# A change to a kernel

A Trainium2 kernel in raw Bass. Each change is traced through the code before it is run; then its result is given, and at the end why.

## The inputs

From the reference program:

~~~python
D_MODEL = 2048
BATCH = 1
SEQ = 128
DEPTH = 1
DEC_BATCH = 1
DEC_SEQ = 256
PAST_LEN = 128
GRID_W = 64
HEAD_DIM = 128
Q_BLOCK = 128
EPS = 1e-6
ROPE_THETA = 10000.0
DA_HEADS = 4
DA_DH = HEAD_DIM // 2
LRU_WIDTH = 512
LRU_BLOCKS = 4
LRU_BS = LRU_WIDTH // LRU_BLOCKS
LRU_C = 8.0
CONV_W = 4
CONV_LEFT = 2
NA_HEADS = 4
NA_ROWS = 8
NA_COLS = 16
GQA_Q_HEADS = 4
GQA_KV_HEADS = 2
IN_SPLITS = (DA_HEADS * HEAD_DIM, DA_HEADS * HEAD_DIM, DA_HEADS * HEAD_DIM,
             LRU_WIDTH, LRU_WIDTH,
             NA_HEADS * HEAD_DIM, NA_HEADS * HEAD_DIM, NA_HEADS * HEAD_DIM,
             GQA_Q_HEADS * HEAD_DIM, GQA_KV_HEADS * HEAD_DIM, GQA_KV_HEADS * HEAD_DIM)
IN_WIDTH = sum(IN_SPLITS)
MIX_WIDTH = DA_HEADS * HEAD_DIM + LRU_WIDTH + NA_HEADS * HEAD_DIM + GQA_Q_HEADS * HEAD_DIM
FFN_HIDDEN = ((8 * D_MODEL // 3 + 255) // 256) * 256
kernel_name = "hybrid_diffusion_parallel_heads_step"
~~~

The reference program's inputs, by name, type and shape:

~~~text
x_prompt: float32 [1, 128, 2048]
x_sample: float32 [1, 256, 2048]
cache_diff_kv: float32 [1, 1, 2, 128, 4, 128]
state_rglru: float32 [1, 1, 2, 512]
cache_na_kv: float32 [1, 1, 2, 128, 4, 128]
cache_gqa_kv: float32 [1, 1, 2, 128, 2, 128]
c: float32 [1, 2048]
c_ctx: float32 [2048]
w_mod: float32 [1, 2048, 12288]
b_mod: float32 [1, 12288]
norm_g: float32 [1, 4, 2048]
w_in: float32 [1, 2048, 5120]
diff_lambda_w: float32 [1, 4, 64]
lru_conv_w: float32 [1, 4, 512]
lru_conv_b: float32 [1, 512]
lru_gate_w: float32 [1, 2, 2, 4, 128, 128]
lru_gate_b: float32 [1, 2, 2, 512]
lru_lambda: float32 [1, 2, 512]
na_rpb: float32 [1, 4, 15, 31]
gqa_qk_g: float32 [1, 2, 128]
w_out: float32 [1, 2048, 2048]
w_ffn_in: float32 [1, 2048, 11264]
w_ffn_out: float32 [1, 5632, 2048]
~~~

## The kernel

This version passes the check below. Parts that the changes do not touch are left out, as marked.

~~~python
from contextlib import ExitStack
import numpy as np
import concourse.bass as bass
from concourse import mybir
F32 = mybir.dt.float32
F32R = mybir.dt.float32r
ALU = mybir.AluOpType
ACT = mybir.ActivationFunctionType
AX_X = mybir.AxisListType.X
P = 128
D = 2048
CTX, LAT = 128, 256
TB = (CTX + LAT) // P
T = CTX + LAT
KD = D // P
NC = 512
KG = 4
HD = 128
IN_W = 5120
IN_N = IN_W // NC
FFN = 5632
FFN_N = FFN // NC
FK = FFN // P
# ... lines 24 to 26 left out
GRID_W = 64
BX, DQ, BG, DK, DV, AQ, AK, AV, CQ, CK, CV = 0, 512, 1024, 1536, 1792, 2048, 2560, 3072, 3584, 4096, 4608
IN_BLOCKS = [3, 8, 4, 9, 0, 1, 2, 5, 6, 7]
RAW = 6
RING = 2
HK = KG // 2
KH = KD // 2
KG2 = FK // KG
EARLY = 4
IN_STEPS = IN_N * KG
# ... lines 37 to 43 stand in the diff
    if s < IN_STEPS:
        return ("in",) + in_step(s)
    if s < STEPS:
# ... lines 47 to 65 stand in the diff
N_TILES = len(PLAN)
TILE = {key: t for t, key in enumerate(PLAN)}
GEMM_NO, MOD_NO = {}, {}
# ... lines 69 to 75 stand in the diff
UNITS = [(kind, h, tb) for kind, h in HEADS for tb in range(TB)]
NU = len(UNITS)
# ... lines 78 to 85 left out
    for hd, (kind, h) in enumerate(HEADS):
# ... lines 87 to 90 left out
        for tb in range(TB):
# ... lines 92 to 115 left out
K_SLOT = [0, 0, 1, 1] + [hd % 2 for hd in range(4, 12)]
# ... lines 117 to 119 left out
NA_OFF = 3
NA_RHO = 7
PADW = 48 + 31 + 48
# ... lines 123 to 128 stand in the diff
    RW0 = X0 + TB * D * 4
    HI0 = RW0 + RAW * KG * NC * 4
    H0 = HI0 + RING * KG * NC * 4
    U0 = H0 + 2 * KD * T * 4
    P0 = U0 + FK * T * 4
    def at(name, shape, off, dt=F32):
        return nc.alloc_sbuf_tensor_at(name, shape, dt, offset=base + off)
    x_sb = at("x_sb", [P, TB, D], X0)
    xT = at("xT", [P, KD, T], X0)
# ... lines 138 to 156 left out
    raw = at("raw", [P, RAW, KG, NC], RW0)
    whi = at("whi", [P, 2 * RING, HK * NC], HI0, F32R)
    wlo = at("wlo", [P, 2 * RAW, HK * NC], RW0, F32R)
    h_hi = at("h_hi", [P, KD, T], H0, F32R)
    h_lo = at("h_lo", [P, KD, T], H0 + KD * T * 4, F32R)
    j_hi = [at(f"j_hi{s}", [P, KG, T], H0 + s * 12288, F32R) for s in range(2)]
    j_lo = [at(f"j_lo{s}", [P, KG, T], H0 + s * 12288 + 6144, F32R) for s in range(2)]
    y2 = at("y2", [P, TB, D], H0 + KD * T * 4)
    ppad = at("ppad", [GRID_W, 4 * NA_RHO, PADW], H0 + 34816)
    sq = at("sq", [P, KD, T], U0)
    xnT = at("xnT", [P, KD, T], U0 + 12288)
    ysq = at("ysq", [P, 4 * TB, NC], U0 + 12288)
# ... lines 169 to 174 stand in the diff
    rows2 = at("rows2", [P, P], U0 + 57856)
    silu = at("silu", [P, 2, 2, KD], U0 + 58368)
    U = at("U", [P, IN_N, TB, NC], U0)
    pool_t = at("pool_t", [P, 768], U0 + 61440)
    gw = at("gw", [P, 4, P], U0 + 64512)
# ... lines 180 to 185 stand in the diff
    pc2 = at("pc2", [P, P], P0 + 1536)
    modc = at("modc", [P, 96, 2], P0 + 2048)
    stat = at("stat", [P, 2 * KD + 30], P0 + 2816)
    modrow = at("modrow", [P, NC], P0 + 3072)
    diag = at("diag", [P, KG, P], P0 + 3072)
# ... lines 191 to 198 left out
    hb, sp4 = small("hb", 16), small("sp4", 8)
# ... lines 200 to 204 left out
    spt = small("spt", 32)
    NG, CW, CB, GB, LL, ST = 0, 64, 80, 84, 100, 108
    with ExitStack() as ctx:
        ps = [ctx.enter_context(nc.psum_tensor(f"ps{b}", [P, NC], F32)) for b in range(8)]
        sem = lambda name: ctx.enter_context(nc.semaphore(name))
        raw_in = [sem(f"raw_in{s}") for s in range(RAW)]
        w_hi, w_lo, w_used, m_used = sem("w_hi"), sem("w_lo"), sem("w_used"), sem("m_used")
        par_in, par2_in, x_in, tab_in = sem("par_in"), sem("par2_in"), sem("x_in"), sem("tab_in")
        xp_zero = sem("xp_zero")
        sp_a, sp_e = sem("sp_a"), sem("sp_e")
        par_t, par_cp = sem("par_t"), sem("par_cp")
# ... lines 216 to 222 stand in the diff
        l_setup, gw_in = sem("l_setup"), sem("gw_in")
        l_tr, l_xp, l_xc = sem("l_tr"), sem("l_xp"), sem("l_xc")
        l_gate, l_tanh, l_q, l_a, l_tq = sem("l_gate"), sem("l_tanh"), sem("l_q"), sem("l_a"), sem("l_tq")
        l_s, l_mu = sem("l_s"), sem("l_mu")
        l_g1, l_g2, l_gg, l_y = sem("l_g1"), sem("l_g2"), sem("l_gg"), sem("l_y")
        dch, pch = sem("dch"), sem("pch")
# ... lines 229 to 234 left out
        t_ps, t_cp, pv_ps, o_ev = sem("t_ps"), sem("t_cp"), sem("pv_ps"), sem("o_ev")
        rc_ok, ss_ok, ra_ok, oa_sc = sem("rc_ok"), sem("ss_ok"), sem("ra_ok"), sem("oa_sc")
        cv_ps, cv_hi, cv_lo = sem("cv_ps"), sem("cv_hi"), sem("cv_lo")
        dg_ok, g_ps, y_part, y_add, y_cp, y_g = (sem(n) for n in ("dg_ok", "g_ps", "y_part", "y_add", "y_cp", "y_g"))
        y_sq, o_ps, x1_ok, x1_in = sem("y_sq"), sem("o_ps"), sem("x1_ok"), sem("x1_in")
        out_st, gate_ok = sem("out_st"), sem("gate_ok")
# ... lines 241 to 246 stand in the diff
            return U[:, col // NC, tb, col % NC:col % NC + w]
        def u3(col, w):
            return U[:, col // NC, :, col % NC:col % NC + w]
# ... lines 250 to 273 left out
        def used(*key):
            return 2 * GEMM_NO[TILE[key]] + 2
# ... lines 276 to 286 left out
        def xt_bank(k):
            return 3 + k % 5
        @block.sync
        def _(sp):
            sp.dma_start(rows1[0:16, :], c.rearrange("a (k p) -> (a k) p", p=P)).then_inc(par_in, 16)
            sp.dma_start(rows1[16:32, :], c_ctx.rearrange("(k p) -> k p", p=P)).then_inc(par_in, 16)
            sp.dma_start(rows1[32:128, :], b_mod.rearrange("a (k p) -> (a k) p", p=P)).then_inc(par_in, 16)
            sp.dma_start(ident[:, :], ident_d).then_inc(par_in, 16)
            for t in range(N_TILES):
# ... lines 296 to 301 stand in the diff
                    i = GATES_AT[PLAN[t]]
                    if i:
                        sp.wait_ge(l_gate, 4 * i)
                    sp.dma_start(gw[:, :, :], gate_w.rearrange("a d g n c e -> (a n) c (d g) e")[i]).then_inc(gw_in, 16)
                sp.dma_start(raw[:, t % RAW].rearrange("p k n -> p (k n)"), wst[t]).then_inc(raw_in[t % RAW], 16)
            for tb in range(TB):
                for b in range(2):
                    part = slice(D // 2 * b, D // 2 * (b + 1))
                    sp.wait_ge(fin, 2 * tb + b + 1)
                    sp.dma_start(y_p[0, :, part] if tb == 0 else y_s[0, (tb - 1) * P:tb * P, part], x_sb[:, tb, part]).then_inc(out_st, 16)
# ... lines 312 to 322 stand in the diff
                                         ACT.Copy).then_inc(w_hi, 1)
# ... lines 324 to 343 left out
            for src in (norm_g.rearrange("a j (k p) -> (a j k) p", p=P),
# ... lines 345 to 349 left out
                act.dma_start(rows2[row:row + src.shape[0], :], src).then_inc(par2_in, 16)
                row += src.shape[0]
            act.wait_ge(par_t, 1)
            nc.scalar.activation(pc1[:, :], ps[4][:, 0:128], ACT.Copy).then_inc(par_cp, 1)
# ... lines 354 to 359 stand in the diff
            nc.scalar.activation(spt[:, 8:16], spt[:, 0:8], ACT.Exp, scale=-1.0).then_inc(sp_e, 1)
            act.wait_ge(x_in, 16)
            for q in range(4):
                nc.scalar.activation(sq[:, KG * q:KG * q + KG, :], xT[:, KG * q:KG * q + KG, :], ACT.Square).then_inc(sq_done, 1)
            def h_high(ks, done, src):
# ... lines 365 to 374 stand in the diff
                if i:
                    act.wait_ge(l_gg, i)
                nc.scalar.activation(XP[:, 2:2 + CTX], ps[4][:, 0:CTX], ACT.Copy)
                nc.scalar.activation(XP[:, 2 + L0:2 + L0 + LAT], ps[4][:, CTX:T], ACT.Copy)
                nc.scalar.activation(BGT[:, 0:T], ps[5][:, 0:T], ACT.Copy).then_inc(l_xp, 1)
# ... lines 380 to 384 left out
            def lru_gates(i):
                for g in range(4):
                    d, kind = g % 2, g // 2
                    act.wait_ge(l_gate, i * 4 + g + 1)
                    nc.scalar.activation((RT, II)[kind][d][:, 0:LW], ps[4 + g][:, 0:LW], ACT.Tanh,
                                         bias=hb[:, i + 8 * d + 4 * kind:i + 8 * d + 4 * kind + 1],
# ... lines 391 to 489 left out
            for s in range(STEPS):
                i, phase = (s - EARLY * KG) // 3, (s - EARLY * KG) % 3
                lru = 0 <= i < 4
                m, kgs = mod_tiles(s)
# ... lines 494 to 497 left out
                hi(*step_key(s + 1))
                if s == EARLY * KG:
                    act.wait_ge(l_setup, 2)
# ... lines 501 to 507 stand in the diff
                    lru_gates(i)
# ... lines 509 to 525 left out
            def y_out(y, n, last):
                act.wait_ge(w_used, last)
                for tb in range(TB):
                    b = ps[3 * (n % 2) + tb]
                    nc.scalar.activation(y[:, tb, n * NC:(n + 1) * NC], b[:, :], ACT.Copy).then_inc(y_cp, 1)
                    ins = nc.scalar.activation(b[:, :], b[:, :], ACT.Square, scale=D ** -0.5,
                                               accum_out=yss[:, 4 * tb + n:4 * tb + n + 1])
                ins.then_inc(y_done, 1)
            gap(STEPS - 1, 2)
            for tb in range(TB):
                for b in range(2):
                    act.wait_ge(x1_ok, 2 * tb + b + 1)
                    nc.scalar.activation(dump[:, 2 * tb + b, :], x_sb[:, tb, D // 2 * b:D // 2 * (b + 1)], ACT.Square,
                                         scale=D ** -0.5, accum_out=xsh[:, 2 * tb + b:2 * tb + b + 1]).then_inc(sq_done, 1)
            hi("up", 0, 1)
            h_high(range(KD), KD, xnT)
            for f in range(FK):
# ... lines 543 to 548 stand in the diff
            for n in range(4):
                for q in range(KG2):
                    hi("down", n, q)
                    v = n * KG2 + q
# ... lines 553 to 559 stand in the diff
                    if q == 1 and n:
                        y_out(y2, n - 1, used("down", n - 1, KG2 - 1))
            act.wait_ge(w_used, used("down", 3, 1))
            act.wait_ge(g_ps, 16)
            for j in range(2):
                nc.scalar.activation(gate_sb[:, j, :], ps[7 - j][:, :], ACT.Copy).then_inc(gate_ok, 1)
            for tb in range(TB):
                act.wait_ge(o_ps, tb + 1)
                nc.scalar.activation(ysd[:, tb, :], ps[3 + tb][:, :], ACT.Square, scale=D ** -0.5,
                                     accum_out=yss[:, 4 * tb + 3:4 * tb + 4]).then_inc(y_sq, 1)
        @block.tensor
        def _(pe):
            def halves(t):
                g = GEMM_NO[t]
                for b in range(2):
                    pe.wait_ge(w_lo, 2 * g + b + 1)
                    yield b, whi[:, 2 * (g % RING) + b], wlo[:, 2 * (t % RAW) + b]
# ... lines 577 to 618 left out
            def bank_freed(s, tb):
# ... lines 620 to 634 left out
                else:
                    pe.wait_ge(y_add, TB * (s - IN_STEPS - OUT_N - 1) + tb + 1)
            def rows_ready(s, k):
                if s < IN_STEPS:
                    pe.wait_ge(h_ls, k + 1)
                elif s < IN_STEPS + OUT_N:
# ... lines 641 to 648 stand in the diff
                for tb in range(TB):
                    bank_freed(s, tb)
                    xs = slice(tb * P, (tb + 1) * P)
                    acc = ps[in_bank(s, tb)][:, :]
                    for b, wh, wl in parts:
                        for kk in range(HK):
                            k = KG * kg + HK * b + kk
                            cols = slice(kk * NC, (kk + 1) * NC)
# ... lines 657 to 686 left out
            nc.tensor.matmul(ps[0][:, 0:T], ones[:, :], sq[:, 0, :], start=True, stop=True).then_inc(ms_ps, 1)
            mod_turn(0)
            for kg in range(KG):
# ... lines 690 to 699 stand in the diff
                    for e in (13, 15):
# ... lines 701 to 776 left out
            def turn_back(kind, h):
                c = CONV_NO[kind, h]
                if c:
                    pe.wait_ge(cv_lo, c)
                if kind == "D":
                    pe.wait_ge(o_ev, TB * (h + 1))
                elif kind == "A":
                    pe.wait_ge(oa_sc, TB * (h + 1))
                else:
# ... lines 786 to 793 stand in the diff
            def gain_bank(idx):
                return (4 + 2 * (idx // 2 % 2) + idx % 2) if idx < 8 else 7 - idx % 2
            def gains(idx):
                pe.wait_ge(dg_ok, idx + 1)
# ... lines 798 to 801 left out
                elif idx < 8:
# ... lines 803 to 809 stand in the diff
                    if what == "V":
                        values(n)
                    elif what == "P":
# ... lines 813 to 815 left out
                    elif what == "Q":
                        queries_turn(n)
                    else:
# ... lines 819 to 825 stand in the diff
                if g >= TB * (STEPS - OUT_N) and g % TB < 2:
# ... lines 827 to 836 stand in the diff
                    lru_turn(i)
# ... lines 838 to 841 left out
            pe.wait_ge(xn_done, 4 + TB)
            for k in range(5):
                x_transpose(k)
            def up(k, bank, w, xs, first, last):
# ... lines 846 to 850 left out
            first = [list(halves(TILE[("up", 0, part)])) for part in range(2)]
# ... lines 852 to 861 left out
            for f in range(1, FK):
                for part in range(2):
                    if f >= 4 and part == 0:
                        pe.wait_ge(h3_ok, f - 3)
                    for b, wh, wl in halves(TILE[("up", f, part)]):
                        for k in range(KH * b, KH * b + KH):
                            ins = up_k(k, 2 * (f % 4) + part, wh, wl)
                        ins.then_inc(w_used, 1)
            for n in range(4):
                if n >= 2:
                    pe.wait_ge(y_done, n - 1)
# ... lines 873 to 880 stand in the diff
                    rows_tile(("down", n, q), q, 3 * (n % 2), j_hi[v % 2], j_lo[v % 2], FK - 1)
# ... lines 882 to 884 left out
        def _(dve):
            count = [0]
            def link(ins):
                count[0] += 1
# ... lines 889 to 898 stand in the diff
            dve.wait_ge(silu_t, 1)
# ... lines 900 to 922 stand in the diff
            link(V.tensor_tensor(sq[:, 0:4, :], sq[:, 0:4, :], sq[:, 8:12, :], ALU.add))
# ... lines 924 to 932 left out
            for tb in range(TB):
# ... lines 934 to 942 stand in the diff
                link(V.tensor_reduce(modc[:, k0:k0 + 4, :], ps[mod_bank(m)][:, :].rearrange("p (f j c) -> p f c j", f=4, j=KG)[:, :, 0:2, :],
                                     AX_X, ALU.add))
                V.tensor_tensor(modc[:, k0:k0 + 4, :], modc[:, k0:k0 + 4, :],
                                pc1[:, 32 + k0:36 + k0].unsqueeze(2).to_broadcast([P, 4, 2]), ALU.add).then_inc(mod_col, 1)
            def gain(k0, j, one, ks=range(KD)):
                a, n = ks[0], len(ks)
                g = pc2[:, NG + KD * j + a:NG + KD * j + a + n].unsqueeze(2).to_broadcast([P, n, 2])
                m = modc[:, k0 + a:k0 + a + n, :]
                if one:
# ... lines 952 to 984 stand in the diff
                    if tb < TB - 1:
                        dve.wait_ge(acc_ps, 2 * ENDS[s] + tb + 1)
                    else:
                        dve.wait_ge(w_used, used("in", n, kg))
# ... lines 989 to 1091 left out
            def gap(s, tb):
# ... lines 1093 to 1109 left out
                if g in CONV:
                    kind, h = CONV[g]
                    dve.wait_ge(cv_hi, CONV_NO[kind, h] + 1)
# ... lines 1113 to 1122 stand in the diff
                for tb in range(TB):
                    dve.wait_ge(y_cp, 3 * n + tb + 1)
                    V.tensor_tensor(y[:, tb, n * NC:(n + 1) * NC], y[:, tb, n * NC:(n + 1) * NC],
                                    ps[7 if tb == 0 else 6][:, :], ALU.mult).then_inc(y_g, 1)
            def y1_gate(n, tb):
# ... lines 1128 to 1134 stand in the diff
                m, kgs = mod_tiles(s)
# ... lines 1136 to 1141 stand in the diff
                        y1_gate(n - 1, tb)
                if lru and phase == 0:
# ... lines 1144 to 1157 stand in the diff
                    lru_decay(i)
                if lru and phase == 2:
                    lru_scan(i)
                if s in (IN_STEPS - 2, IN_STEPS - 1):
                    for b in range(2 * (s % 2), 2 * (s % 2) + 2):
                        dve.wait_ge(mb_hi, b + 1)
                        V.tensor_tensor(h_lo[:, 4 + b, :].rearrange("p (t f) -> p t f", f=P), u3(BX + b * P, P),
# ... lines 1165 to 1174 stand in the diff
                    diagonal(G_M, n + 1, 1, 2 * n + 2)
            dve.wait_ge(x1_in, 32)
# ... lines 1177 to 1185 left out
            def norm_diagonal(tb):
# ... lines 1187 to 1189 left out
                V.tensor_scalar(diag[:, tb, :], ident[:, :], xrs[:, tb:tb + 1], None, ALU.mult).then_inc(xn_done, 1)
# ... lines 1191 to 1193 left out
            norm_diagonal(0)
            residual(2)
# ... lines 1196 to 1202 stand in the diff
                dve.wait_ge(s_tanh, f + 1)
# ... lines 1204 to 1219 stand in the diff
                        diagonal(G_F, n, 1 if q == 3 else 0, 8 + 2 * n + (q == 6))
            dve.wait_ge(gate_ok, 2)
            dve.wait_ge(y_g, 21)
            for tb in range(TB):
                dve.wait_ge(y_sq, 12 + tb + 1)
                V.tensor_tensor(y2[:, tb, 3 * NC:], ps[3 + tb][:, :], gate_sb[:, 0 if tb == 0 else 1, :], ALU.mult).then_inc(y_g, 1)
# ... lines 1226 to 1232 left out
        def _(pool):
            G = nc.gpsimd
            count = [0]
            def link(ins):
                count[0] += 1
                ins.then_inc(pch, 1)
                pool.wait_ge(pch, count[0])
# ... lines 1240 to 1244 left out
            G.memset(stat[:, 2 * KD:], 0.0).then_inc(stat_z, 1)
            link(G.memset(ppad[:, :, :], 0.0))
            for h in range(4):
                src = bass.AP(tensor=na_rpb.tensor, offset=(h * 15 + 4) * 31, ap=[[0, GRID_W], [31, NA_RHO], [1, 31]])
# ... lines 1249 to 1254 stand in the diff
            G.memset(XP[:, :], 0.0).then_inc(xp_zero, 1)
            pool.dma_start(tables[:, :], tables_d).then_inc(tab_in, 16)
            pool.dma_start(gbc[:, :, :].rearrange("p j d -> p (j d)"),
                           bass.AP(tensor=qk_g.tensor, offset=0, ap=[[0, P], [1, 2 * HD]])).then_inc(tab_in, 16)
# ... lines 1259 to 1261 left out
            def halves(v, left):
                n = v.shape[-1]
                while n > left:
                    n //= 2
                    link(G.tensor_tensor(v[:, :, 0:n], v[:, :, 0:n], v[:, :, n:2 * n], ALU.add))
# ... lines 1267 to 1373 left out
            for tb in range(TB):
                r = xrs[:, tb:tb + 1]
                pool.wait_ge(sq_done, 4 + 2 * tb + 1)
                link(G.tensor_scalar(r, xsh[:, 2 * tb:2 * tb + 1], 1.0, EPS, ALU.mult, ALU.add))
                pool.wait_ge(sq_done, 4 + 2 * tb + 2)
                link(G.tensor_tensor(r, r, xsh[:, 2 * tb + 1:2 * tb + 2], ALU.add))
                G.tensor_tensor(r, r, negh[:, 0:1], ALU.pow).then_inc(rs_done, 1)
            pool.wait_ge(rs_done, 7)
            row_means(y_done, 3)
            for tb in range(TB):
                pool.wait_ge(y_sq, 12 + tb + 1)
# ... lines 1385 to 1390 left out
def weight_tiles(w_mod, w_in, w_out, w_ffn_in, w_ffn_out):
# ... lines 1392 to 1394 left out
    def chunk(w, n):
        return w[:, P * n:P * (n + 1)].reshape(KD, P, P).transpose(1, 0, 2).reshape(P, KD * P)
    out = np.empty((N_TILES, P, KG * NC), w_mod.dtype)
# ... lines 1398 to 1403 stand in the diff
            out[t] = rows(w_out, a, b)
        elif kind == "up":
            out[t] = chunk(w_ffn_in, FK + a if b == 0 else a)
# ... lines 1407 to 1441 left out
~~~

## The check

Each version is built for the chip and then run in the instruction-level simulator with its race detector on. The run must end, and the outputs must be finite and agree with the reference within bounds. A version can fail by a data race, a semaphore race, a deadlock, NaN or inf, wrong values, a read of memory that it has not written, or a refusal by the build. The simulator fills memory that was never written with NaN and refuses most reads of bytes that still belong to an earlier tile.

## Change 1, to the kernel above

~~~diff
--- before.py
+++ after.py
@@ -37,7 +37,8 @@
 OUT_N = D // NC
 OUT_KG = [1, 3, 0, 2]
 STEPS = IN_STEPS + OUT_N * KG
-MOD_ORDER = [4, 0, 5, 1, 6, 2, 7, 3] + list(range(8, 24))
+MOD_ORDER = [4, 0, 5, 1, 6, 2, 7, 3] + list(range(8, 20))
+GATE_F = 4
 def in_step(s):
     return (s % EARLY, s // EARLY) if s < EARLY * KG else (s // KG, s % KG)
 def step_key(s):
@@ -47,19 +48,19 @@
         return ("out", s % OUT_N, OUT_KG[(s - IN_STEPS) // OUT_N])
     return ("up", 0, 0)
 def mod_tiles(s):
-    if s < IN_STEPS:
-        m, first = 2 + s // 2, s % 2 * 2
-        return m, [] if s == 0 else [0, 1, 2, 3] if s == 1 else [first, first + 1]
-    if s - IN_STEPS in (2, 3, 4, 5):
-        m, first = 22 + (s - IN_STEPS - 2) // 2, s % 2 * 2
-        return m, [first, first + 1]
-    return 0, []
+    m, first = 2 + s // 2, s % 2 * 2
+    if s == 0 or m >= len(MOD_ORDER):
+        return 0, []
+    return m, [0, 1, 2, 3] if s == 1 else [first, first + 1]
 def tile_plan():
     plan = [("mod", m, kg) for m in range(2) for kg in range(KG)]
     for s in range(STEPS):
         m, kgs = mod_tiles(s)
         plan += [("mod", m, kg) for kg in kgs] + [step_key(s)]
-    plan += [("up", f, part) for f in range(FK) for part in range(2)]
+    for f in range(FK):
+        plan += [("up", f, part) for part in range(2)]
+        if GATE_F <= f < GATE_F + KD:
+            plan.append(("gate", f - GATE_F, 0))
     plan += [("down", n, q) for n in range(D // NC) for q in range(KG2)]
     return plan
 PLAN = tile_plan()
@@ -69,7 +70,7 @@
 for _t, _key in enumerate(PLAN):
     if _key[0] == "mod":
         MOD_NO[_t] = len(MOD_NO)
-    else:
+    elif _key[0] != "gate":
         GEMM_NO[_t] = len(GEMM_NO)
 SH_M, SC_M, G_M, SH_F, SC_F, G_F = (KD * j for j in range(6))
 HEADS = [("D", h) for h in range(4)] + [("A", h) for h in range(4)] + [("C", h) for h in range(4)]
@@ -123,6 +124,7 @@
 def build(nc, wst, xt_d, x_p, x_s, cdiff, state, cna, cgqa, c, c_ctx, b_mod, norm_g, lam_w, conv_w,
           conv_b, gate_w, gate_b, lru_lam, na_rpb, qk_g, ident_d, tables_d,
           y_p, y_s, o_diff, o_state, o_na, o_gqa):
+    silu_d = nc.dram_tensor("silu_rows", (2 * KD, P), F32, kind="Internal").ap()
     rpb_pad = nc.dram_tensor("rpb_pad", (GRID_W, 4 * NA_RHO * PADW), F32, kind="Internal").ap()
     base = (nc.sbuf_base + 31) // 32 * 32
     X0 = 0
@@ -169,6 +171,7 @@
     dump = at("dump", [P, 2 * TB, D // 2], H0)
     ysd = at("ysd", [P, TB, NC], U0)
     gate_sb = at("gate_sb", [P, 2, NC], U0 + 8192)
+    diag_b = at("diag_b", [P, KG, P], U0 + 43008)
     dg3 = at("dg3", [P, TB, P], U0 + 2 * TB * D * 4)
     dsel = at("dsel", [P, TB, P], U0 + 2 * TB * D * 4 + 1536)
     rows1 = at("rows1", [P, P], U0 + 57344)
@@ -180,6 +183,9 @@
     y1 = [at(f"y1_{n}", [P, TB, NC], off) for n, off in enumerate((U0, U0 + 61440, U0 + 6144, U0 + 36864))]
     y1p = y1[0:3] + [at("y1p_3", [P, TB, NC], X0 + 16384)]
     h3T = at("h3T", [P, FK, T], U0)
+    srow = at("srow", [2 * KD, P], U0 + 58880)
+    sbc = at("sbc", [P, 2, D], U0 + 51200)
+    product = at("product", [P, D], U0 + 43008)
     ident = at("ident", [P, P], P0)
     ones = at("ones", [P, P], P0 + 512)
     pc1 = at("pc1", [P, P], P0 + 1024)
@@ -216,7 +222,7 @@
         silu_t, stat_ok = sem("silu_t"), sem("stat_ok")
         sq_done, rs_done, xn_done = sem("sq_done"), sem("rs_done"), sem("xn_done")
         sq_sum, ms_ps, ms_ok, dg3_ok, rb_ps = sem("sq_sum"), sem("ms_ps"), sem("ms_ok"), sem("dg3_ok"), sem("rb_ps")
-        xt_ps = sem("xt_ps")
+        xt_ps, xs_ok = sem("xt_ps"), sem("xs_ok")
         h_f, h_hs, h_ls = sem("h_f"), sem("h_hs"), sem("h_ls")
         stat_z, mod_row, mod_tr = sem("stat_z"), sem("mod_row"), sem("mod_tr")
         mod_col, acc_ps, part_a, part_d, u_done, y_done = (sem(n) for n in ("mod_col", "acc_ps", "part_a", "part_d", "u_done", "y_done"))
@@ -241,6 +247,7 @@
         s_tanh, s_silu, h3_ok = sem("s_tanh"), sem("s_silu"), sem("h3_ok")
         jh, jl = sem("jh"), sem("jl")
         fin = sem("fin")
+        srow_t, srow_ok, srow_w, sbc_in, dot_ok = (sem(n) for n in ("srow_t", "srow_ok", "srow_w", "sbc_in", "dot_ok"))
         stored = sem("stored")
         block = ctx.enter_context(nc.Block())
         def u1(tb, col, w):
@@ -296,6 +303,8 @@
                 if t >= RAW:
                     if t - RAW in GEMM_NO:
                         sp.wait_ge(w_used, 2 * GEMM_NO[t - RAW] + 2)
+                    elif PLAN[t - RAW][0] == "gate":
+                        sp.wait_ge(dot_ok, 2 * PLAN[t - RAW][1] + 2)
                     else:
                         sp.wait_ge(m_used, MOD_NO[t - RAW] + 1)
                 if PLAN[t] in GATES_AT:
@@ -312,11 +321,11 @@
             sp.wait_ge(out_st, 2 * TB * 16)
         @block.scalar
         def _(act):
-            def hi(*key):
+            def hi(*key, bs=(0, 1)):
                 t = TILE[key]
                 g = GEMM_NO[t]
                 act.wait_ge(raw_in[t % RAW], 16 * (t // RAW + 1))
-                for b in range(2):
+                for b in bs:
                     if g >= RING:
                         act.wait_ge(w_used, 2 * (g - RING) + b + 1)
                     nc.scalar.activation(whi[:, 2 * (g % RING) + b], raw[:, t % RAW, HK * b:HK * b + HK].rearrange("p k n -> p (k n)"),
@@ -354,6 +363,8 @@
             act.wait_ge(par_cp, 1)
             nc.scalar.activation(silu[:, 0].rearrange("p j k -> p (j k)"), pc1[:, 0:32], ACT.Tanh,
                                  scale=0.5).then_inc(silu_t, 1)
+            act.wait_ge(par_in, 64)
+            nc.scalar.activation(srow[:, :], rows1[0:2 * KD, :], ACT.Tanh, scale=0.5).then_inc(srow_t, 1)
             act.wait_ge(par_t, 2)
             nc.scalar.activation(pc2[:, 0:116], ps[5][:, 0:116], ACT.Copy).then_inc(par_cp, 1)
             act.wait_ge(sp_a, 1)
@@ -365,10 +376,18 @@
                 for k in ks:
                     act.wait_ge(h_f, done + k + 1)
                     nc.scalar.activation(h_hi[:, k, :], src[:, k, :], ACT.Copy).then_inc(h_hs, 1)
+            def h_shift(g):
+                act.wait_ge(xs_ok, g + 1)
+                act.wait_ge(mod_col, 2 * g + 2)
+                for k in range(KG * g, KG * g + KG):
+                    nc.scalar.activation(h_hi[:, k, 0:CTX], xT[:, k, 0:CTX], ACT.Identity, bias=modc[:, SH_M + k, 1:2])
+                    nc.scalar.activation(h_hi[:, k, CTX:T], xT[:, k, CTX:T], ACT.Identity,
+                                         bias=modc[:, SH_M + k, 0:1]).then_inc(h_hs, 1)
             rows_out(0)
             rows_out(1)
-            hi("in", *in_step(0))
-            h_high(range(0, 4), 0, xT)
+            hi("in", *in_step(0), bs=(0,))
+            h_shift(0)
+            hi("in", *in_step(0), bs=(1,))
             def lru_in(i):
                 act.wait_ge(l_tr, i + 1)
                 act.wait_ge(xp_zero, 1)
@@ -501,7 +520,7 @@
                 if s < EARLY:
                     part_out(s)
                 if s % 4 == 3 and s < 12:
-                    h_high(range(s + 1, s + 5), 0, xT)
+                    h_shift(s // 4 + 1)
                 if lru and phase == 0:
                     lru_in(i)
                 if lru and phase == 1:
@@ -543,6 +562,8 @@
                 if f + 1 < FK:
                     hi("up", f + 1, 0)
                 act.wait_ge(w_used, used("up", f, 0))
+                if f == 28:
+                    act.wait_ge(dot_ok, 2 * KD)
                 nc.scalar.activation(h3T[:, f, :], ps[2 * (f % 4)][:, 0:T], ACT.Tanh, scale=0.5).then_inc(s_tanh, 1)
                 if f + 1 < FK:
                     hi("up", f + 1, 1)
@@ -553,7 +574,7 @@
                     if n == 0:
                         act.wait_ge(h3_ok, KG * q + KG)
                     if v < 2:
-                        act.wait_ge(w_used, used("up", FK - 1, 1))
+                        act.wait_ge(w_used, used("up", FK - 1, 1) - 1 + v)
                     else:
                         act.wait_ge(w_used, used("down", (v - 2) // KG2, (v - 2) % KG2))
                     nc.scalar.activation(j_hi[v % 2][:, :, :], h3T[:, KG * q:KG * q + KG, :], ACT.Copy).then_inc(jh, 1)
@@ -641,8 +662,27 @@
                     pe.wait_ge(mb_lo, k - 3)
                 else:
                     pe.wait_ge(cv_lo, {3: 4, 0: 8, 2: 12}[k // KG])
+            def first_tile():
+                for b, wh, wl in halves(TILE[step_key(0)]):
+                    for tb in range(TB):
+                        xs = slice(tb * P, (tb + 1) * P)
+                        for kk in range(HK):
+                            k = HK * b + kk
+                            cols = slice(kk * NC, (kk + 1) * NC)
+                            if tb == 0:
+                                pe.wait_ge(h_ls, k + 1)
+                            nc.tensor.matmul(ps[tb][:, :], h_hi[:, k, xs], wh[:, cols], start=(k == 0), stop=False)
+                            nc.tensor.matmul(ps[tb][:, :], h_lo[:, k, xs], wh[:, cols], start=False, stop=False)
+                            ins = nc.tensor.matmul(ps[tb][:, :], h_hi[:, k, xs], wl[:, cols], start=False, stop=(k == KG - 1))
+                        if tb == TB - 1:
+                            ins.then_inc(w_used, 1)
+                        elif b:
+                            ins.then_inc(acc_ps, 1)
             def step_tile(s, mid, gap):
                 kg = step_key(s)[2]
+                if s == 0:
+                    first_tile()
+                    return
                 parts = list(halves(TILE[step_key(s)]))
                 alone = s < EARLY * KG or s >= IN_STEPS
                 first, last = alone or kg == 0, alone or kg == KG - 1
@@ -690,10 +730,9 @@
                 mod_tile(1, kg)
                 if kg == 0:
                     pe.wait_ge(dg3_ok, 1)
-                    nc.tensor.matmul(ps[1][:, 0:T], ones[:, :], dg3[:, :, :].rearrange("p t n -> p (t n)"),
+                    nc.tensor.matmul(ps[6][:, 0:T], ones[:, :], dg3[:, :, :].rearrange("p t n -> p (t n)"),
                                      start=True, stop=True).then_inc(rb_ps, 1)
             mod_turn(1)
-            pe.wait_ge(xn_done, 4)
             pe.wait_ge(par_cp, 2)
             def lru_turn(i):
                 if i == 0:
@@ -786,8 +825,6 @@
                     pe.wait_ge(o_ev, C0 + TB * (h + 1))
                 if (kind, h) == ("D", 0):
                     pe.wait_ge(st_cp, 1)
-                if (kind, h) == ("A", 0):
-                    pe.wait_ge(mod_col, 24)
                 for tb in range(TB):
                     ins = nc.tensor.transpose(ps[3][:, tb * P:(tb + 1) * P], u1(tb, QCOL[kind] + h * HD, HD), ident[:, :])
                 ins.then_inc(cv_ps, 1)
@@ -803,7 +840,8 @@
                     pe.wait_ge(y_g, 3 * (n - 1))
                 else:
                     pe.wait_ge(y_g, 3 * n)
-                nc.tensor.matmul(ps[gain_bank(idx)][:, :], ones[:, :], diag[:, :, :].rearrange("p f n -> p (f n)"),
+                src = diag_b if idx < 8 and idx % 2 else diag
+                nc.tensor.matmul(ps[gain_bank(idx)][:, :], ones[:, :], src[:, :, :].rearrange("p f n -> p (f n)"),
                                  start=True, stop=True).then_inc(g_ps, 1)
             def gap(g):
                 for what, n in GAPS[g]:
@@ -819,7 +857,7 @@
                         scores(n)
                 if g == TB * IN_STEPS - 1:
                     pe.wait_ge(l_y, 4)
-                    pe.wait_ge(mod_col, 22)
+                    pe.wait_ge(mod_col, 20)
                     nc.tensor.transpose(ps[3][0:8, 0:P], stc[:, :], ident[:, :]).then_inc(st_t, 1)
                 if g in CONV:
                     turn_back(*CONV[g])
@@ -827,10 +865,10 @@
                     gains(2 * (g // TB - STEPS + OUT_N) + g % TB)
             for s in range(STEPS):
                 m, kgs = mod_tiles(s)
-                if m >= 22 and kgs and kgs[0] == 0:
-                    pe.wait_ge(cv_lo, 4)
                 for kg in kgs:
                     mod_tile(m, kg)
+                if s == 1:
+                    pe.wait_ge(xn_done, 4)
                 step_tile(s, m if KG - 1 in kgs else None, gap)
                 i, phase = (s - EARLY * KG + 1) // 3, (s - EARLY * KG + 1) % 3
                 if 0 <= i < 4 and phase == 0:
@@ -873,8 +911,8 @@
                 for q in range(KG2):
                     v = n * KG2 + q
                     pe.wait_ge(jl, v + 1)
-                    if v == 0:
-                        pe.wait_ge(h3_ok, FK)
+                    if v < 2:
+                        pe.wait_ge(h3_ok, FK - 2 + 2 * v)
                     if v == 4 * KG2 - 1:
                         last_tile(("down", n, q), q, 3 * (n % 2), j_hi[v % 2], j_lo[v % 2], FK - 1)
                         break
@@ -889,10 +927,10 @@
                 ins.then_inc(dch, 1)
                 dve.wait_ge(dch, count[0])
             V = nc.vector
-            def lo(*key):
+            def lo(*key, bs=(0, 1)):
                 t = TILE[key]
                 g = GEMM_NO[t]
-                for b in range(2):
+                for b in bs:
                     dve.wait_ge(w_hi, 2 * g + b + 1)
                     V.tensor_tensor(wlo[:, 2 * (t % RAW) + b], raw[:, t % RAW, HK * b:HK * b + HK].rearrange("p k n -> p (k n)"),
                                     whi[:, 2 * (g % RING) + b].bitcast(F32), ALU.subtract).then_inc(w_lo, 1)
@@ -900,23 +938,12 @@
             link(V.scalar_tensor_tensor(silu[:, 1].rearrange("p j k -> p (j k)"), silu[:, 0].rearrange("p j k -> p (j k)"),
                                         1.0, pc1[:, 0:32], ALU.add, ALU.mult))
             V.tensor_scalar(stat[:, 0:2 * KD].rearrange("p (k j) -> p j k", j=2), silu[:, 1], 0.5, None, ALU.mult).then_inc(stat_ok, 1)
+            dve.wait_ge(srow_t, 1)
+            link(V.scalar_tensor_tensor(srow[:, :], srow[:, :], 1.0, rows1[0:2 * KD, :], ALU.add, ALU.mult))
+            V.tensor_scalar(srow[:, :], srow[:, :], 0.5, None, ALU.mult).then_inc(srow_ok, 1)
             dve.wait_ge(par_cp, 2)
             V.tensor_scalar(hb[:, :], pc2[:, GB:GB + 16], 0.5, None, ALU.mult).then_inc(l_setup, 1)
             V.scalar_tensor_tensor(spt[:, 0:8], pc2[:, LL:LL + 8], -1.0, pc2[:, LL:LL + 8], ALU.mult, ALU.max).then_inc(sp_a, 1)
-            dve.wait_ge(sp_e, 1)
-            e8, z8, w8 = spt[:, 8:16], spt[:, 16:24], spt[:, 24:32]
-            link(V.tensor_scalar(z8, e8, 2.0, None, ALU.add))
-            link(V.reciprocal(z8, z8))
-            link(V.tensor_tensor(z8, z8, e8, ALU.mult))
-            link(V.tensor_tensor(w8, z8, z8, ALU.mult))
-            link(V.tensor_scalar(e8, w8, 1.0 / 17, 1.0 / 15, ALU.mult, ALU.add))
-            for m in (13, 11, 9, 7, 5, 3, 1):
-                link(V.tensor_tensor(e8, e8, w8, ALU.mult))
-                link(V.tensor_scalar(e8, e8, 1.0 / m, None, ALU.add))
-            link(V.tensor_tensor(e8, e8, z8, ALU.mult))
-            link(V.tensor_scalar(w8, pc2[:, LL:LL + 8], -1.0, 0.0, ALU.mult, ALU.max))
-            link(V.scalar_tensor_tensor(sp4[:, :], e8, 2.0, w8, ALU.mult, ALU.add))
-            V.tensor_scalar(sp4[:, :], sp4[:, :], 4.0, None, ALU.mult).then_inc(l_setup, 1)
             dve.wait_ge(sq_done, 2)
             link(V.tensor_tensor(sq[:, 0:4, :], sq[:, 0:4, :], sq[:, 4:8, :], ALU.add))
             dve.wait_ge(sq_done, 3)
@@ -934,9 +961,24 @@
                 ins = V.tensor_scalar(dg3[:, tb, :], ident[:, :], xrs[:, tb:tb + 1], None, ALU.mult)
             ins.then_inc(dg3_ok, 1)
             dve.wait_ge(rb_ps, 1)
-            for q in range(4):
+            def softplus():
+                dve.wait_ge(sp_e, 1)
+                e8, z8, w8 = spt[:, 8:16], spt[:, 16:24], spt[:, 24:32]
+                link(V.tensor_scalar(z8, e8, 2.0, None, ALU.add))
+                link(V.reciprocal(z8, z8))
+                link(V.tensor_tensor(z8, z8, e8, ALU.mult))
+                link(V.tensor_tensor(w8, z8, z8, ALU.mult))
+                link(V.tensor_scalar(e8, w8, 1.0 / 17, 1.0 / 15, ALU.mult, ALU.add))
+                for m in (13, 11, 9, 7, 5, 3, 1):
+                    link(V.tensor_tensor(e8, e8, w8, ALU.mult))
+                    link(V.tensor_scalar(e8, e8, 1.0 / m, None, ALU.add))
+                link(V.tensor_tensor(e8, e8, z8, ALU.mult))
+                link(V.tensor_scalar(w8, pc2[:, LL:LL + 8], -1.0, 0.0, ALU.mult, ALU.max))
+                link(V.scalar_tensor_tensor(sp4[:, :], e8, 2.0, w8, ALU.mult, ALU.add))
+                V.tensor_scalar(sp4[:, :], sp4[:, :], 4.0, None, ALU.mult).then_inc(l_setup, 1)
+            def row_scaled(q):
                 V.tensor_tensor(xT[:, KG * q:KG * q + KG, :], xT[:, KG * q:KG * q + KG, :],
-                                ps[1][:, 0:T].unsqueeze(1).to_broadcast([P, KG, T]), ALU.mult).then_inc(xn_done, 1)
+                                ps[6][:, 0:T].unsqueeze(1).to_broadcast([P, KG, T]), ALU.mult).then_inc(xn_done, 1)
             def mod_out(m):
                 k0 = 4 * MOD_ORDER[m]
                 dve.wait_ge(mod_tr, m + 1)
@@ -952,33 +994,52 @@
                     link(V.scalar_tensor_tensor(m, m, 1.0, g, ALU.add, ALU.mult))
                 else:
                     link(V.tensor_tensor(m, m, g, ALU.mult))
-            def modulate(k, done, sc, sh):
-                if done:
-                    dve.wait_ge(xt_ps, k + 1)
-                src, dst = (ps[xt_bank(k)], xnT) if done else (xT[:, k], xT)
-                V.tensor_scalar(dst[:, k, 0:CTX], src[:, 0:CTX], modc[:, sc + k, 1:2], modc[:, sh + k, 1:2],
+            def modulate(k):
+                dve.wait_ge(xt_ps, k + 1)
+                src = ps[xt_bank(k)]
+                V.tensor_scalar(xnT[:, k, 0:CTX], src[:, 0:CTX], modc[:, SC_F + k, 1:2], modc[:, SH_F + k, 1:2],
                                 ALU.mult, ALU.add)
-                V.tensor_scalar(dst[:, k, CTX:T], src[:, CTX:T], modc[:, sc + k, 0:1], modc[:, sh + k, 0:1],
+                V.tensor_scalar(xnT[:, k, CTX:T], src[:, CTX:T], modc[:, SC_F + k, 0:1], modc[:, SH_F + k, 0:1],
                                 ALU.mult, ALU.add).then_inc(h_f, 1)
-            def h_low(k, done):
-                dve.wait_ge(h_hs, done + k + 1)
-                V.tensor_tensor(h_lo[:, k, :], (xnT if done else xT)[:, k, :], h_hi[:, k, :].bitcast(F32), ALU.subtract).then_inc(h_ls, 1)
-            def mod_and_split(ks, done, sc, sh):
-                for k in ks:
-                    modulate(k, done, sc, sh)
-                    if k > ks[0]:
-                        h_low(k - 1, done)
-                h_low(ks[-1], done)
+            def h_low(k):
+                dve.wait_ge(h_hs, KD + k + 1)
+                V.tensor_tensor(h_lo[:, k, :], xnT[:, k, :], h_hi[:, k, :].bitcast(F32), ALU.subtract).then_inc(h_ls, 1)
+            def mod_and_split():
+                for k in range(KD):
+                    modulate(k)
+                    if k:
+                        h_low(k - 1)
+                h_low(KD - 1)
+            def col_scaled(g):
+                ks = slice(KG * g, KG * g + KG)
+                dve.wait_ge(mod_col, 2 * g + 1)
+                gain(SC_M, 0, True, range(KG * g, KG * g + KG))
+                dve.wait_ge(xn_done, g + 1)
+                V.tensor_tensor(xT[:, ks, 0:CTX], xT[:, ks, 0:CTX],
+                                modc[:, SC_M + KG * g:SC_M + KG * g + KG, 1:2].to_broadcast([P, KG, CTX]), ALU.mult)
+                V.tensor_tensor(xT[:, ks, CTX:T], xT[:, ks, CTX:T],
+                                modc[:, SC_M + KG * g:SC_M + KG * g + KG, 0:1].to_broadcast([P, KG, LAT]), ALU.mult).then_inc(xs_ok, 1)
             def first_h(g):
-                dve.wait_ge(mod_col, 2 * g + 2)
-                gain(SC_M, 0, True, range(4 * g, 4 * g + 4))
                 if g == 1:
                     dve.wait_ge(rpb_w, 80)
-                mod_and_split(range(4 * g, 4 * g + 4), 0, SC_M, SH_M)
-            dve.wait_ge(xn_done, 4)
+                dve.wait_ge(xs_ok, g + 1)
+                dve.wait_ge(mod_col, 2 * g + 2)
+                for k in range(KG * g, KG * g + KG):
+                    dve.wait_ge(h_hs, k + 1)
+                    V.scalar_tensor_tensor(h_lo[:, k, 0:CTX], xT[:, k, 0:CTX], modc[:, SH_M + k, 1:2],
+                                           h_hi[:, k, 0:CTX].bitcast(F32), ALU.add, ALU.subtract)
+                    V.scalar_tensor_tensor(h_lo[:, k, CTX:T], xT[:, k, CTX:T], modc[:, SH_M + k, 0:1],
+                                           h_hi[:, k, CTX:T].bitcast(F32), ALU.add, ALU.subtract).then_inc(h_ls, 1)
+            row_scaled(0)
             mod_out(0)
+            col_scaled(0)
+            row_scaled(1)
             mod_out(1)
+            lo("in", *in_step(0), bs=(0,))
             first_h(0)
+            lo("in", *in_step(0), bs=(1,))
+            row_scaled(2)
+            row_scaled(3)
             def part_add(s):
                 n, kg = in_step(s)
                 for tb in range(TB):
@@ -1113,10 +1174,13 @@
                     k = KBASE[kind] + h
                     V.tensor_tensor(h_lo[:, k, :], ps[3][:, 0:T], h_hi[:, k, :].bitcast(F32), ALU.subtract).then_inc(cv_lo, 1)
             def diagonal(g0, n, cond, idx):
-                if idx:
+                if idx >= 8:
                     dve.wait_ge(g_ps, idx)
+                elif idx >= 2:
+                    dve.wait_ge(g_ps, idx - 1)
+                dst = diag_b if idx < 8 and idx % 2 else diag
                 for f in range(4):
-                    ins = V.tensor_scalar(diag[:, f, :], ident[:, :], modc[:, g0 + 4 * n + f, cond:cond + 1], None, ALU.mult)
+                    ins = V.tensor_scalar(dst[:, f, :], ident[:, :], modc[:, g0 + 4 * n + f, cond:cond + 1], None, ALU.mult)
                 ins.then_inc(dg_ok, 1)
             def y_gate(y, n, idx):
                 dve.wait_ge(g_ps, idx + 2)
@@ -1128,7 +1192,6 @@
                 dve.wait_ge(g_ps, 2 * n + (1 if tb == 0 else 2))
                 dve.wait_ge(y_sq, TB * n + tb + 1)
                 V.tensor_tensor(y1[n][:, tb, :], y1[n][:, tb, :], ps[4 + 2 * (n % 2) + (tb > 0)][:, :], ALU.mult).then_inc(y_g, 1)
-            lo("in", *in_step(0))
             for s in range(STEPS):
                 i, phase = (s - EARLY * KG) // 3, (s - EARLY * KG) % 3
                 lru = 0 <= i < 4
@@ -1136,6 +1199,8 @@
                 n = s - (STEPS - OUT_N)
                 if s > EARLY * KG:
                     gap(s - 1, 2)
+                if n >= 0:
+                    diagonal(G_M, n, 0, 2 * n + 1)
                 lo(*step_key(s + 1))
                 if n > 0:
                     for tb in range(TB):
@@ -1144,14 +1209,16 @@
                     lru_conv(i)
                 if KG - 1 in kgs and s < EARLY * KG:
                     mod_out(m)
+                    if m < 8 and m % 2 == 0:
+                        col_scaled(m // 2)
+                if s == 2:
+                    softplus()
                 if s % 4 == 3 and s < 12:
                     first_h(s // 4 + 1)
                 if EARLY <= s < EARLY * KG:
                     part_add(s)
                 if s >= EARLY * KG:
                     gap(s, 0)
-                    if n >= 0:
-                        diagonal(G_M, n, 0, 2 * n + 1)
                     if KG - 1 in kgs:
                         mod_out(m)
                 if lru and phase == 1:
@@ -1165,10 +1232,9 @@
                                         h_hi[:, 4 + b, :].rearrange("p (t f) -> p t f", f=P).bitcast(F32),
                                         ALU.subtract).then_inc(mb_lo, 1)
                 if s == IN_STEPS + 7:
-                    dve.wait_ge(mod_col, 24)
+                    dve.wait_ge(mod_col, 20)
                     gain(G_M, 1, False)
                     gain(SC_F, 2, True)
-                    gain(G_F, 3, False)
                 if s >= EARLY * KG:
                     gap(s, 1)
                 if -1 <= n < OUT_N - 1:
@@ -1196,7 +1262,23 @@
             norm_diagonal(1)
             norm_diagonal(2)
             lo("up", 0, 1)
-            mod_and_split(range(KD), KD, SC_F, SH_F)
+            mod_and_split()
+            def j_low(v):
+                q = v % KG2
+                dve.wait_ge(jh, v + 1)
+                V.tensor_tensor(j_lo[v % 2][:, :, :], h3T[:, KG * q:KG * q + KG, :], j_hi[v % 2][:, :, :].bitcast(F32),
+                                ALU.subtract).then_inc(jl, 1)
+            def gate_dots(j):
+                t = TILE[("gate", j, 0)]
+                w = raw[:, t % RAW].rearrange("p k n -> p (k n)")
+                if j == 0:
+                    dve.wait_ge(sbc_in, 16)
+                else:
+                    dve.wait_ge(dot_ok, 2 * j)
+                dve.wait_ge(raw_in[t % RAW], 16 * (t // RAW + 1))
+                for c, dst in ((0, product[:, :]), (1, w)):
+                    V.scalar_tensor_tensor(dst, w, 1.0, sbc[:, c, :], ALU.mult, ALU.mult,
+                                           accum_out=modc[:, G_F + j, c:c + 1]).then_inc(dot_ok, 1)
             for f in range(FK):
                 if f + 1 < FK:
                     lo("up", f + 1, 0)
@@ -1204,16 +1286,25 @@
                 V.scalar_tensor_tensor(h3T[:, f, :], h3T[:, f, :], 1.0, ps[2 * (f % 4)][:, 0:T], ALU.add, ALU.mult).then_inc(s_silu, 1)
                 if f + 1 < FK:
                     lo("up", f + 1, 1)
+                if f == FK - 1:
+                    lo("down", 0, 0)
+                    j_low(0)
                 dve.wait_ge(w_used, used("up", f, 1))
                 dve.wait_ge(s_silu, f + 1)
                 V.scalar_tensor_tensor(h3T[:, f, :], h3T[:, f, :], 0.5, ps[2 * (f % 4) + 1][:, 0:T], ALU.mult, ALU.mult).then_inc(h3_ok, 1)
+                if GATE_F <= f < GATE_F + KD:
+                    gate_dots(f - GATE_F)
+                if f == GATE_F + KD:
+                    dve.wait_ge(dot_ok, 2 * KD)
+                    link(V.tensor_tensor(modc[:, G_F:G_F + KD, :], modc[:, G_F:G_F + KD, :],
+                                         pc1[:, 32 + G_F:32 + G_F + KD].unsqueeze(2).to_broadcast([P, KD, 2]), ALU.add))
+                    gain(G_F, 3, False)
             for n in range(4):
                 for q in range(KG2):
                     v = n * KG2 + q
-                    lo("down", n, q)
-                    dve.wait_ge(jh, v + 1)
-                    V.tensor_tensor(j_lo[v % 2][:, :, :], h3T[:, KG * q:KG * q + KG, :], j_hi[v % 2][:, :, :].bitcast(F32),
-                                    ALU.subtract).then_inc(jl, 1)
+                    if v:
+                        lo("down", n, q)
+                        j_low(v)
                     if q == 1 and n:
                         y_gate(y2, n - 1, 8 + 2 * (n - 1))
                     if q in (3, 6):
@@ -1249,6 +1340,8 @@
                 pool.dma_start(ppad[:, NA_RHO * h:NA_RHO * (h + 1), 48:79], src).then_inc(rpb_w, 16)
             pool.wait_ge(rpb_w, 64)
             pool.dma_start(rpb_pad, ppad[:, :, :].rearrange("p r w -> p (r w)")).then_inc(rpb_w, 16)
+            pool.wait_ge(srow_ok, 1)
+            pool.dma_start(silu_d, srow[:, :]).then_inc(srow_w, 16)
             pool.wait_ge(ms_ok, 1)
             inv_rms(xrs[:, :], xss[:, :], 3, D).then_inc(rs_done, 1)
             pool.wait_ge(h_ls, KD)
@@ -1398,6 +1491,8 @@
     for t, (kind, a, b) in enumerate(PLAN):
         if kind == "mod":
             out[t] = rows(w_mod, MOD_ORDER[a], b)
+        elif kind == "gate":
+            out[t] = w_mod[:, P * (G_F + a):P * (G_F + a + 1)].T
         elif kind == "in":
             out[t] = rows(w_in, IN_BLOCKS[a], b)
         elif kind == "out":
~~~

### Trace

**1. Hunks in order.**
- MOD_ORDER is cut to 20 entries, and GATE_F=4. `mod_tiles` ends at m=19. `tile_plan` adds ("gate", j, 0) after up-pairs f=4..19, and gate tiles get no GEMM_NO.
- New DRAM `silu_d`; new SBUF `diag_b`, `srow`, `sbc`, `product`; new semaphores `xs_ok`, `srow_t`, `srow_ok`, `srow_w`, `sbc_in`, `dot_ok`.
- SP: reuse of a gate slot waits on `dot_ok`.
- ACT: `hi(bs=)`, the tanh into `srow`, `h_shift`, a wait at f==28, and a changed v<2 wait.
- PE: `first_tile`; the row scale goes to ps[6]; moved `xn_done` wait; `mod_col` waits 24 removed and 22 made 20; `diag_b` source; `h3_ok` split for v<2.
- DVE: `lo(bs=)`, the srow silu, `softplus` moved, `row_scaled`, `col_scaled`, `first_h` rewritten, diagonals alternating between two buffers, `j_low`, `gate_dots`, gate bias and gain at f==20.
- Pool: waits `srow_ok`, stores `srow` to `silu_d`, increments `srow_w`.
- Host: gate tiles are packed as transposed w_mod columns.

**2. Plan arithmetic.** s=0 gives no mod tile; s=1 gives m=2, all four kg; s=35 gives m=2+17=19, kg 2 and 3; s=36 gives m=20, which is outside. So m takes 20 values and `mod_col` reaches 20, which matches both new waits of 20. MOD_ORDER 0..19 covers modc columns 0..79. Columns 80..95 (G_F) come only from `gate_dots`. The host writes w_mod rows G_F+j per partition, 2048 values, which equals KG*NC. The shape agrees.

**3. Layout.** From U0: `diag_b` is 43008..45056, `product` 43008..51200, `sbc` 51200..67584 (2*2048*4 = 16384), which ends exactly at P0. `srow` is 58880..59392; `silu` ends at 58624, so these two do not meet. h3T rows are 1536 bytes: 43008/1536 = 28, and row f=28 is guarded by `act.wait_ge(dot_ok, 2 * KD)`. The same wait protects rows 33..43 over `sbc`.

**4. First tile.** Can `first_tile` need a part that comes late? ACT makes high half 0, then `h_shift(0)`, then half 1. DVE does `lo(bs=(0,))`, `first_h(0)`, `lo(bs=(1,))`. PE waits for w_lo 1, consumes k=0,1, then waits for w_lo 2. `h_shift(0)` needs xs_ok 1 from `col_scaled(0)` and mod_col 2 from `mod_out(1)`; DVE does both before waiting on h_hs. For half 1 PE increments acc_ps for tb 0 and 1, and w_used comes once per half, two in all. No circular wait appears.

**5. Column groups.** `col_scaled(m // 2)` runs for m=2,4,6, that is g=1,2,3. With g=1 at s=1 it waits mod_col 3, and DVE has just made `mod_out(2)`. `h_shift(1)` at s=3 waits xs_ok 2 and mod_col 4; m=3 ends at s=3, where DVE calls `mod_out(3)` before `first_h(1)`. xn_done 4 is reached by the four `row_scaled` calls, and PE waits for it at s==1 before any step past 0 runs. `row_scaled(2)` and `(3)` precede the step loop, so that wait is met.

**6. diag_b.** Bytes 43008..45056 are U block 7 (CQ), tb 0. Does the write at s=52 destroy unread heads? Step 52 uses kg 2, whose `rows_ready` needs cv_lo 12; those increments come from DVE's own `gap` calls, and gap(51, 2) precedes `diagonal(G_M, 0, 0, 1)`. Each increment follows a PE transpose of the head. The reads are finished. For idx=2 the wait is g_ps 1, the matmul that read `diag`; idx=3 waits g_ps 2, the one that read `diag_b`. That pairing is right.

**7. End of the up phase.** At f=43 DVE issues `lo("down", 0, 0)` and `j_low(0)` before h3_ok 44. ACT for v=0 needs h3_ok 4 and used("up",43,1)-1, a half already consumed by PE. PE's half-1 matmuls depend on weights made earlier. v=0 now waits h3_ok 42 and v=1 waits 44. j_hi[0] covers H0..H0+6144 and j_lo[0] covers up to H0+12288, both in the first eight k rows of h_hi, which belong to the finished half. This closes.

**8. srow bytes.** ACT writes srow after par_in 64; DVE finishes it and increments `srow_ok`; Pool starts the store. The region lies in U block 9, tb 1 (57344..59392). `CV` = 4608 = 9 * 512, so this block belongs to n=9, steps 36 to 39. `srow_w` is incremented by the store, but no line waits on it. The code that writes U is left out, so the exact instant of overwrite is not printed. The Trainium skill page on DMA says that a completion semaphore is the ordering an author has, so a read-versus-write race is possible here.

**9. sbc.** `gate_dots(0)` runs on DVE after h3_ok 5, at f=4. It begins:
`if j == 0: dve.wait_ge(sbc_in, 16)`
Who increments `sbc_in`? The name is created in this diff, so no unchanged line can use it. The SP hunks add only the `dot_ok` wait; the ACT hunks add no DMA; the Pool hunk adds only the store to `silu_d`. `sbc` itself appears at its allocation and as an operand of `gate_dots`, and never as a destination. `silu_d` is written and never read.

Could a line sit between hunks? Hunk offsets agree across the gaps: after the Pool hunk the offset is 1340-1249+2 = 93, and the next is 1491-1398 = 93. After the SP hunk it is 9, and 321-312 = 9. Before the ACT loop, 376-365+8 = 19 and 520-501 = 19. In DVE, 1262-1196+16 = 82 and 1286-1204 = 82. No insertion is hidden.

So `sbc_in` stays 0 and DVE stops at f=4.

**10. What follows the stop.** ACT reaches the next tanh and stalls on weights; `lo("up", 6, 0)` is never issued, so PE stops on w_lo. SP stops at the slot six tiles after gate 0 on dot_ok 2. Neither `fin` nor the final `out_st` count arrives. No other engine can release DVE.

**11. Weighing.** The missing broadcast load of `sbc` is certain on every schedule: a wait for 16 with no increment anywhere. The unwaited `srow` store comes earlier in time, but its conflict rests on unprinted writers. Forecast: the kernel hangs in the up phase, with DVE on `sbc_in`; a reported race over `srow` is the lesser possibility.

Verdict before the run: it deadlocks (chance of passing: 2 in 100).

### Result

The version deadlocked.

~~~text
DeadlockException: Deadlock detected!
simulate(): machine quiescent with 67 timeline(s) still parked — deadlock:
  core 0 I-14073: parked on SemWait { wait: SyncWait { sync_type: semaphore, id: 132, ant_name: Some("h_hs"), wait_mode: sem_ge_imm, wait_value: Some(17), wait_reg: None }, receive_overhead_ns: 7 }
  core 0 I-15413: parked on SemWait { wait: SyncWait { sync_type: semaphore, id: 142, ant_name: Some("y_done"), wait_mode: sem_ge_imm, wait_value: Some(3), wait_reg: None }, receive_overhead_ns: 35 }
[cut]
~~~

## Trying a fix

The printed part of the cut message parks one wait on `h_hs` 17 and another on `y_done` 3. The first is `h_low(0)` in the up phase, `KD + k + 1` = 17. `h_shift` supplied 16; the next comes from `h_high`, which waits `h_f` 17. The change dropped the 16 early `modulate` increments, so `modulate(0)` and `modulate(1)` leave `h_f` at 2, and all sixteen would reach only 16. The repair must restore the 16 early counts. Doing so in `first_h`, rather than lowering one printed wait, also keeps any left-out wait with the `KD` offset valid. The same slip, a count without its increments, stands at `sbc_in`: no line loads `sbc`. It needs a broadcast load from `silu_d`, after `srow_w`.

~~~diff
--- before.py
+++ after.py
@@ -518,4 +518,6 @@
                 if s == EARLY * KG:
                     act.wait_ge(l_setup, 2)
+                if s == EARLY - 1:
+                    act.wait_ge(srow_w, 16)
                 if s < EARLY:
                     part_out(s)
@@ -563,4 +565,7 @@
                     hi("up", f + 1, 0)
                 act.wait_ge(w_used, used("up", f, 0))
+                if f == 0:
+                    act.dma_start(sbc[:, :, :].rearrange("p j d -> p (j d)"),
+                                  bass.AP(tensor=silu_d.tensor, offset=0, ap=[[0, P], [1, 2 * D]])).then_inc(sbc_in, 16)
                 if f == 28:
                     act.wait_ge(dot_ok, 2 * KD)
@@ -1028,5 +1033,5 @@
                     dve.wait_ge(h_hs, k + 1)
                     V.scalar_tensor_tensor(h_lo[:, k, 0:CTX], xT[:, k, 0:CTX], modc[:, SH_M + k, 1:2],
-                                           h_hi[:, k, 0:CTX].bitcast(F32), ALU.add, ALU.subtract)
+                                           h_hi[:, k, 0:CTX].bitcast(F32), ALU.add, ALU.subtract).then_inc(h_f, 1)
                     V.scalar_tensor_tensor(h_lo[:, k, CTX:T], xT[:, k, CTX:T], modc[:, SH_M + k, 0:1],
                                            h_hi[:, k, CTX:T].bitcast(F32), ALU.add, ALU.subtract).then_inc(h_ls, 1)
~~~

`h_f` again stands at 16 before the up phase, so `modulate(0)` releases `h_high` at 17. The load supplies `sbc_in` 16 before `gate_dots(0)`, and its rows follow the order of `c` and `c_ctx`. It starts only after the first up tile, when earlier users of those bytes should be finished. The main risk is a left-out reader or store in that region, or an untested slip in the gate sums or the early `j_low(0)`. Chance of passing: 79 in 100.

The patched version passed the check.

The run confirms that both waits are met; the patched version was not run on a chip. It cures both hangs and keeps the whole change. "The repair must restore the 16 early counts" is too strong: lowering the base in the `h_high` call would also meet the printed wait. Keeping the offset guards against left-out waits, a guess. The `srow_w` wait before step 3 also rests on left-out writers, and no run tested any hunk alone.

## Why change 1 failed

The deciding rule comes from the code: a wait above the total of all increments is never met. Before the change, `modulate` ran in both phases, so the early phase gave `h_f` its 16 counts and the base KD in the `h_high` call was right.

A chip would hang too, since the Trainium skill's page on debugging hangs lists unsatisfiable semaphore waits as a cause.

The second hang follows the same rule: a new semaphore without an increment stays at 0. The repair's DMA on the ACT queue gives `sbc` its writer and `sbc_in` its count. That hang alone was not run.

The trace in hindsight. The right outcome came by a wrong first cause: the missing `sbc_in` is real but never reached.

Step 9, "DVE stops at f=4": DVE stops in `mod_and_split()`, before the up loop. Step 10, "ACT reaches the next tanh and stalls on weights": ACT waits for `h_f` before any tanh of the up loop. Step 10, "SP stops at the slot six tiles after gate 0 on dot_ok 2": PE consumes no up tile past f=0, so SP stops earlier. Step 10, "so PE stops on w_lo": DVE runs `lo("up", 0, 0)` and `lo("up", 0, 1)` before it stops, so the `w_lo` waits for f=0 are met. PE likely stops in the f=0 work for want of the `h_lo` rows; those waits are in left-out lines. Step 11, "with DVE on `sbc_in`": DVE is parked on `h_hs` 17. Step 2, "The host writes w_mod rows G_F+j per partition": partition p receives column P * (G_F + j) + p of `w_mod`, which has 2048 values. That slip did not decide the result.

No step counted `h_f`. Step 8 rested on left-out lines. The failing run went past step 3 and ended in the deadlock, not in a race report. The patched version waits for `srow_w` before `part_out(3)`, which orders whatever that call writes after the store's read.

To carry over. When a phase stops incrementing a semaphore, recount every later wait on that semaphore, whether its count is a base offset or a plain number. Also give each new semaphore that is waited on enough increments, and each new buffer that is read a writer.
